# A change to a kernel

A Trainium2 kernel in raw Bass. Each change is traced through the code before it is run; then its result is given, and at the end why.

## The inputs

From the reference program:

~~~python
D_MODEL = 2048
BATCH = 1
SEQ = 256
DEPTH = 2
N_MIXERS = 2
N_LAYERS_A = (DEPTH + 1) // 2
N_LAYERS_B = DEPTH // 2
DSA_PATTERNS = ((128, 1), (512, 4), (2048, 16))
DSA_GROUPS = len(DSA_PATTERNS)
DSA_HEADS = 16
DSA_HEAD_DIM = 128
DSA_WIDTH = DSA_HEADS * DSA_HEAD_DIM
DSA_BLOCK = 128
DSA_IN = 3 * DSA_GROUPS * DSA_WIDTH + DSA_WIDTH
MLA_HEADS = 16
MLA_Q_RANK = 512
MLA_KV_RANK = 512
MLA_NOPE = 128
MLA_ROPE = 64
MLA_V = 128
MLA_WIDTH = MLA_HEADS * MLA_V
MLA_IN = MLA_Q_RANK + MLA_KV_RANK + MLA_ROPE + MLA_WIDTH
MLA_QBLOCK = 128
ROPE_THETA = 10000.0
RMS_EPS = 1e-6
LN_EPS = 1e-5
DEEPNORM_ALPHA = (2 * DEPTH) ** 0.25
DEEPNORM_BETA = (8 * DEPTH) ** -0.25
CHUNK = 64
EPS = 1e-6
NEG = -1e30
CONV_K = 4
HD_A = 128
W_A = D_MODEL // 2
H_A = W_A // HD_A
LOOKBACK = 8
BAND = (LOOKBACK + 1) * CHUNK
REL_MAX = 256
H_B = 4
W_B = D_MODEL // 2
HD_B = W_B // H_B
FORGET_BIAS = 3.0
W_C = D_MODEL // 2
N_BLK_C = 8
BLK_C = W_C // N_BLK_C
C_RG = 8.0
HD_D = 128
def setup_inputs(seed=0):
    out = dict(first_inputs(seed))
    for name, value in second_inputs(seed + 1).items():
        if name != "x":
            out[name + "_2"] = value
    return out
def setup_inputs(seed=0):
    import zlib
    import numpy as np
    out = dict(_drawn_inputs(seed))
    spreads = {}
    factors = {'mla_q_norm': 8.0,
     'mla_kv_norm': 8.0,
     'ev_qn_gain_2': 8.0,
     'ev_kn_gain_2': 8.0,
     'ev_rel_bias_2': 4.734,
     'od_conv_c_b_2': 4.293,
     'od_gate_b_2': 6.961,
     'od_onorm_2': 3.558}
    for name, (base, spread) in spreads.items():
        noise = np.random.default_rng([zlib.crc32(name.encode()), seed]).standard_normal(out[name].shape)
        drawn = base * np.exp(spread * noise) if base else spread * noise
        out[name] = jnp.asarray(drawn.astype(out[name].dtype))
    for name, factor in factors.items():
        out[name] = (out[name] * factor).astype(out[name].dtype)
    return out
~~~

## The kernel

This version passes the check below. Parts that the changes do not touch are left out, as marked.

~~~python
from contextlib import ExitStack
import math
import numpy as np
import concourse.bass as bass
import concourse.mybir as mybir
F32 = mybir.dt.float32
F32R = mybir.dt.float32r
I32 = mybir.dt.int32
ALU = mybir.AluOpType
ACT = mybir.ActivationFunctionType
AX = mybir.AxisListType
P = 128
D = 2048
S = 256
TB = S // P
KT = D // P
N = 512
# ... lines 18 to 26 left out
AHEAD = 3
# ... lines 28 to 34 left out
class Marks:
    def __init__(self, sem, names):
        self.sem, self.n, self.names = sem, 0, []
        for name in names.split():
            name, _, k = name.partition("*")
# ... lines 40 to 42 left out
    def up(self, name):
        assert self.names[self.n % len(self.names)] == name, (name, self.names[self.n % len(self.names)])
        self.n += 1
        return self.sem, 1
    def at(self, turn, name):
        return self.sem, turn * len(self.names) + self.place[name] + 1
    def all(self, turns):
        return self.sem, turns * len(self.names)
def run(side):
    for _ in side:
        pass
def turns(n):
    for _ in range(n):
# ... lines 56 to 100 left out
    for _ in side:
        for _ in range(n):
# ... lines 103 to 112 left out
def build_program(nc, a, out, layers=(0, 1, 2, 3)):
    assert tuple(layers) == (0, 1, 2, 3)
    ctx = ExitStack()
    with ctx:
# ... lines 117 to 120 left out
        def sem(name):
            return ctx.enter_context(nc.semaphore(name))
        raw = sb("raw", [P, 4, 4, N])
        whi = sb("whi", [P, 4, 2, N], F32R)
        wlo = sb("wlo", [P, 4, 2, N], F32R)
# ... lines 126 to 142 left out
        ps = ctx.enter_context(nc.psum_tensor("ps", [P, 8, N], F32))
        class Carve:
            def __init__(self, at=0):
                self.at = at
            def __call__(self, *shape):
# ... lines 148 to 151 left out
                if len(shape) > 1:
                    names = "abcd"[:len(shape)]
                    ap = ap.rearrange(f"p ({' '.join(names)}) -> p {' '.join(names)}", **dict(zip(names, shape)))
# ... lines 155 to 163 stand in the diff
            [sem("gw_in"), sem("alog_in"), sem("dtb_in"), sem("onorm_in")]
        const = marks("const", "zero ident ones nhalf")
        setup_d = marks("setup_d", "zero vec")
        setup_p = marks("setup_p", "vec")
        rope_d = marks("rope_d", "pos ang*2 k0 k1 r*3 lim rc gt sub end")
        rope_a, rope_p = marks("rope_a", "raw tab"), marks("rope_p", "tab")
        m0_g = marks("m0_g", "iota zero first0 first1 band0 band1 same1 same2")
        m0_d = marks("m0_d", "bits0 low0 high0 bits1 low1 high1")
        xt_p, xt_a, xt_d = marks("xt_p", "t"), marks("xt_a", "hi"), marks("xt_d", "lo")
        yt_p, yt_a, yt_d = marks("yt_p", "t"), marks("yt_a", "hi"), marks("yt_d", "lo")
# ... lines 174 to 190 left out
        ct_p, ct_a, ct_d = marks("ct_p", "t"), marks("ct_a", "hi"), marks("ct_d", "lo")
        e1_a = marks("e1_a", "out*4")
        p1_d, p1_g = marks("p1_d", "t r"), marks("p1_g", "cos")
        c2_d = marks("c2_d", "gq copy bias0 bias1")
        c2_g = marks("c2_g", "zero low high ones sel one")
        e2_a, e2_d = marks("e2_a", "q v tanh"), marks("e2_d", "gate")
        p2_a, p2_g, p2_p = marks("p2_a", "v sq copy*2"), marks("p2_g", "pow"), marks("p2_p", "turn*2")
# ... lines 198 to 307 left out
        class L3:
# ... lines 309 to 314 left out
            sp, sp1, sp2, tmp8, hgb = c(8), c(8), c(8), c(8), c(16)
# ... lines 316 to 342 left out
        places, at = {}, 0
        for name, _, n in rows:
# ... lines 345 to 349 left out
        GAINS = {2: "ev", 3: "od"}
        tokens = [slice(tb * P, (tb + 1) * P) for tb in range(TB)]
        def head_scales(h):
# ... lines 353 to 359 stand in the diff
            return n, [(lambda r, s=s: r[:, 2 * s:2 * s + 2, 0:n],
                        w[2 * pairs[2 * j + s] * P:2 * (pairs[2 * j + s] + 1) * P, c0:c0 + n]
                        .rearrange("(t p) n -> p t n", p=P)) for s in range(2)]
# ... lines 363 to 366 left out
        def by_block(w, c0, j):
            return N, [(lambda r, s=s: block_half(r[:, 2 * s:2 * s + 2]),
                        w[(8 * j + 4 * s) * P:(8 * j + 4 * s + 4) * P, c0:c0 + HALF].rearrange("(t p) n -> p t n", p=P))
# ... lines 370 to 375 stand in the diff
                            w[:, 2 * p * n + c:2 * p * n + c + m].rearrange("(t p) c -> p t c", p=P)) for o, c, m in places]
        def all_rows(w, c0, n):
            return n, [(lambda r, s=s: whole_half(r[:, 2 * s:2 * s + 2], n),
# ... lines 379 to 383 left out
        def few_high(h, n):
            return flat(whi[:, h % 4])[:, 0:16 * low_at(n)].rearrange("p (t n) -> p t n", t=8)[:, :, 0:n]
        def few_low(h, n):
            return flat(whi[:, h % 4])[:, 0:16 * low_at(n)].rearrange("p (t n) -> p t n", t=8)[:, :, low_at(n):low_at(n) + n]
        def few_both(h, n):
            return flat(whi[:, h % 4])[:, 0:16 * low_at(n)].rearrange("p (t n) -> p t n", t=8)[:, :, 0:low_at(n) + n]
# ... lines 390 to 413 left out
        def weights():
            for pair in range(8):
                cols = [pair * HALF + (3 * g + t) * D for g, t in L0.BLOCKS]
                for c in cols[0:6]:
                    yield from (by_block(L0.w, c, j) for j in range(2))
                for n in (6, 8):
                    yield from (by_columns(L0.w, cols[n:n + 2], j) for j in range(4))
            yield from last_weights(L0.w_out, 0)
            yield from (by_rows(L1.w, 0, N, j) for j in range(4))
            yield all_rows(L1.w, 1024, 64)
            for c0 in (512, *(1088 + N * s for s in range(4))):
                yield from (by_rows(L1.w, c0, N, j) for j in range(4))
            for quad in range(4):
                for p in range(2):
                    yield by_heads(L1.wq, 2 * quad + p, L1.QH)
                    yield by_heads(L1.wkv, 2 * quad + p, L1.KH)
            yield from last_weights(L1.w_out, 1)
            for pair in range(4):
                for t in (0, 2):
                    cols = [pair * HALF + t * L2.W, pair * HALF + (t + 1) * L2.W]
                    yield from (by_columns(L2.w, cols, j) for j in range(4))
                    if pair + t == 0:
                        yield all_rows(L2.w, 9 * L2.W, 8)
            for s in range(2):
                yield from (by_rows(L2.w, 8 * L2.W + s * N, N, j) for j in range(4))
            for head in range(4):
                for t in (4, 6):
                    cols = [head * HALF + t * L2.W, head * HALF + (t + 1) * L2.W]
                    yield from (by_columns(L2.w, cols, j) for j in range(4))
            yield from last_weights(L2.w_out, 2)
            yield all_rows(L3.w, 6 * L3.W, 16)
            for c0 in (0, N):
                yield from (by_rows(L3.w, c0, N, j) for j in range(4))
            for half in range(2):
                for pair in (2 * half, 2 * half + 1):
                    cols = [pair * HALF + 2 * L3.W, pair * HALF + 3 * L3.W]
                    yield from (by_columns(L3.w, cols, j) for j in range(4))
                    if pair == 2 * half:
                        yield from (by_rows(L3.w, 4 * L3.W + half * N, N, j) for j in range(4))
            for c0 in (L3.W, L3.W + N, 5 * L3.W, 5 * L3.W + N):
                yield from (by_rows(L3.w, c0, N, j) for j in range(4))
            yield from last_weights(L3.w_out, 3)
        nothing = iter(())
        widths = [n for n, _ in weights()]
        loaded = [0] * 4
# ... lines 459 to 471 stand in the diff
                if u >= 4:
                    sp.wait_ge(lo_done, 2 * (u - 4) + 2)
                for dst, src in halves:
                    sp.dma_start(dst(raw[:, u % 4]), src).then_inc(raw_in[u % 4], 16)
                if u == 3:
                    sp.dma_start(small[:, 8:8 + TB].bitcast(I32), a["positions"][0].rearrange("(p t) -> p t", t=TB),
                                 allow_slow_non_contiguous=True).then_inc(tab_in[0], 16)
                    sp.dma_start(L0.inv, row(a["inv_freq"], 96)).then_inc(tab_in[1], 16)
                if u == 8:
                    sp.wait_ge(*setup_d.at(0, "zero"))
                    for name, src, n in rows:
                        g, o = places[name] // P, places[name] % P
                        sp.dma_start(vrows[o:o + n, g, :], src).then_inc(vec_in, 16)
                if u in ROWS_AT:
                    q = ROWS_AT.index(u)
                    sp.wait_ge(*xt_p.at(7, "t"))
                    sp.dma_start(x[:, :, q * N:(q + 1) * N],
                                 a["x"][0].rearrange("(t p) d -> p t d", p=P)[:, :, q * N:(q + 1) * N]).then_inc(rows_in[q], 16)
            out_rows = out[0].rearrange("(t p) d -> p t d", p=P)
            for q in range(3):
                sp.wait_ge(*add_d.at(3, f"add{q}"))
                sp.dma_start(out_rows[:, :, q * N:(q + 1) * N], x[:, :, q * N:(q + 1) * N]).then_inc(x_out[q], 16)
            for tb in range(TB):
                sp.wait_ge(*add_d.at(3, f"add{3 + tb}"))
                sp.dma_start(out_rows[:, tb, 3 * N:D], x[:, tb, 3 * N:D]).then_inc(x_out[3 + tb], 16)
            for n in range(5):
                sp.wait_ge(x_out[n], 16)
        def tensor(pe):
            half = [0]
            def unit(side, k0, n, bank, start, stop, fine=False, then=None):
                for s in range(2):
                    h = half[0]
                    pe.wait_ge(lo_done, h + 1)
                    for l in range(2):
                        k = k0 + 2 * s + l
                        hi, lo = whi[:, h % 4, l, 0:n], wlo[:, h % 4, l, 0:n]
                        for tb in range(TB):
                            o = ps[:, bank + tb, 0:n]
                            pe.matmul(o, xh[:, k, tokens[tb]], hi, start=start and s + l == 0, stop=False)
                            pe.matmul(o, xh[:, k, tokens[tb]], lo, start=False, stop=False)
                            m = pe.matmul(o, xl[:, k, tokens[tb]], hi, start=False, stop=stop and s + l == 2)
                            if l == 1 and tb == TB - 1:
                                m.then_inc(half_done, 1)
# ... lines 515 to 519 left out
                    if s == 1 and then is not None:
                        then()
                    if not fine:
                        next(side, None)
            def block_by_rows(side, bank, wait_x):
# ... lines 525 to 535 stand in the diff
                                if k:
                                    pe.matmul(ps[:, bank + c, 0:S], lo[:, t, cols], xh[:, k, :], start=False, stop=False)
# ... lines 538 to 545 stand in the diff
                        half[0] += 1
                        next(side, None)
            def few_columns(side, n, bank, layer=None, between=None):
                for s in range(2):
                    h = half[0]
                    pe.wait_ge(lo_done, h + 1)
                    both_, hi = few_both(h, n), few_high(h, n)
                    for t in range(8):
                        k = 8 * s + t
                        if layer is not None and k % 2 == 0:
                            pe.wait_ge(*xt_d.at(8 * layer + k // 2, "lo"))
# ... lines 557 to 561 left out
                        if t == 7:
                            m.then_inc(half_done, 1)
# ... lines 564 to 566 left out
                    if s == 0 and between is not None:
# ... lines 568 to 571 left out
            def four(bank, src):
                for i in range(4):
                    m = pe.transpose(ps[:, bank, i * P:(i + 1) * P], src(i // 2, i % 2), ident[:, :])
                return m
            def keep_warm(n, bank):
                for _ in range(n):
# ... lines 578 to 584 stand in the diff
                    four(4 + g % 4, lambda l, tb: x[:, tb, (2 * g + l) * P:(2 * g + l + 1) * P]).then_inc(*xt_p.up("t"))
            def first_slab(layer):
                keep_warm(14, 7)
                turn_x(layer, (0,))
                keep_warm(6, 7)
                for g in range(8):
                    h = half[0]
                    pe.wait_ge(*xt_d.at(8 * layer + g, "lo"))
                    pe.wait_ge(lo_done, h + 1)
                    for l in range(2):
                        k = 2 * g + l
                        hi, lo = whi[:, h % 4, l], wlo[:, h % 4, l]
                        for tb in range(TB):
                            o = ps[:, tb, :]
                            pe.matmul(o, xh[:, k, tokens[tb]], hi, start=k == 0, stop=False)
                            pe.matmul(o, xh[:, k, tokens[tb]], lo, start=False, stop=False)
                            m = pe.matmul(o, xl[:, k, tokens[tb]], hi, start=False, stop=k == KT - 1)
                        if k == 0:
                            turn_x(layer, (1,))
                    m.then_inc(half_done, 1)
                    half[0] += 1
                    if g < 6:
                        turn_x(layer, (g + 2,))
            def turning_x(layer):
                def then(j):
                    return (lambda: turn_x(layer, (2 * j, 2 * j + 1))) if j < 3 else None
# ... lines 611 to 617 left out
            def turning_y(layer, ready):
                def then(j):
                    def turn():
                        for i in (2 * j, 2 * j + 1):
                            if i < EARLY[layer]:
                                if i >= 2:
                                    pe.wait_ge(*yt_d.at(8 * layer + i - 2, "lo"))
# ... lines 625 to 627 left out
            def last_unit(k0, bank):
                for tb in range(TB):
                    for s in range(2):
                        h = half[0] + s
                        pe.wait_ge(lo_done, h + 1)
                        for l in range(2):
                            k = k0 + 2 * s + l
                            hi, lo = whi[:, h % 4, l], wlo[:, h % 4, l]
# ... lines 636 to 639 left out
                        if tb:
                            m.then_inc(half_done, 1)
# ... lines 642 to 644 left out
            def last_product(layer, side, free, rest, ended, fine=False):
# ... lines 646 to 652 left out
                pe.wait_ge(*yt_d.at(8 * layer + EARLY[layer] - 1, "lo"))
                for u, (s, m) in enumerate(LAST_UNITS):
                    if u < 3 or u == 6:
                        pe.wait_ge(*yt_d.at(8 * layer + 2 * m + 1, "lo"))
# ... lines 657 to 681 left out
            def tables():
# ... lines 683 to 687 left out
                pe.wait_ge(*rope_a.at(0, "raw"))
# ... lines 689 to 695 left out
            def heads0(pair):
                yield
                for hh in range(2):
                    def scores():
                        for tb in range(TB):
                            for g in range(3):
                                q, k = L0.qk[:, 2 * g, hh, tokens[tb]], L0.qk[:, 2 * g + 1, hh, tokens[tb] if g else slice(0, S)]
                                o = slice((1 + g) * P, (2 + g) * P) if g else slice(0, S)
# ... lines 704 to 715 left out
                    if hh == 0:
                        pe.wait_ge(*p0_d.at(pair, "r5"))
                    yield from attend(2 * pair + hh, scores, turned, pv, 3, hh == 1)
# ... lines 719 to 728 stand in the diff
                    if s >= 2:
                        pe.wait_ge(*s0_d.at(pair, f"sum{s - 2}"))
                    elif pair:
# ... lines 732 to 738 left out
            last_product(0, heads0(7), [yt_d.at(5, "lo"), e0_a.all(8)], [], [hd_d.at(15, "fin")])
            def norms():
                pe.wait_ge(*rope_a.at(0, "raw"))
# ... lines 742 to 746 left out
            def unit_of_heads(side, kind):
                for s in range(2):
                    h = half[0]
                    pe.wait_ge(lo_done, h + 1)
                    for l in range(2):
                        k = 4 * kind + 2 * s + l
                        first, last = s + l == 0, s + l == 2
                        for g in range(2 if kind else 3):
                            o = ps[:, 2 * kind + g // 2, g % 2 * S:(g % 2 + 1) * S]
                            hi, lo = whi[:, h % 4, l, g * P:(g + 1) * P], wlo[:, h % 4, l, g * P:(g + 1) * P]
                            pe.matmul(o, hi, xh[:, k, :], start=first and g != 1, stop=False)
                            pe.matmul(o, lo, xh[:, k, :], start=False, stop=False)
                            m = pe.matmul(o, hi, xl[:, k, :], start=False, stop=last and g != 0)
                        if kind:
                            hi, lo = whi[:, h % 4, l, S:N], wlo[:, h % 4, l, S:N]
                            for tb in range(TB):
                                o = ps[:, 3, tb * S:(tb + 1) * S]
                                pe.matmul(o, xh[:, k, tokens[tb]], hi, start=first and tb == 0, stop=False)
                                pe.matmul(o, xh[:, k, tokens[tb]], lo, start=False, stop=False)
                                m = pe.matmul(o, xl[:, k, tokens[tb]], hi, start=False, stop=last and tb == 1)
                        if l == 1:
                            m.then_inc(half_done, 1)
# ... lines 769 to 801 left out
            def turning_c(s):
                def turn():
                    pe.wait_ge(*la_d.at(0, "norm"))
                    pe.wait_ge(*la_a.at(0, "rows"))
                    for g in range(2):
                        if s:
                            pe.wait_ge(*ct_d.at(g, "lo"))
                        four(4 + g, lambda l, tb: L1.cc[:, s, tb, (2 * g + l) * P:(2 * g + l + 1) * P]).then_inc(*ct_p.up("t"))
                return turn if s < 2 else None
            def early_y():
                yield from turns(3)
                for i in range(4):
                    if i:
                        pe.wait_ge(*yt_d.at(8 + i - 1, "lo"))
# ... lines 816 to 823 left out
            for quad in range(4):
# ... lines 825 to 831 left out
                for p in range(2):
                    for kind in range(2):
                        if p or quad:
                            pe.wait_ge(*e1_a.at(quad - 1 + p, f"out{2 * (1 - p) + kind}"))
                        else:
                            pe.wait_ge(*g1_a.at(2 + kind, "tanh"))
                            pe.wait_ge(*ct_d.at(1 + 2 * kind, "lo"))
# ... lines 839 to 869 left out
            def gate_vectors():
# ... lines 871 to 875 left out
                for name, src, o in (("rli", L2.li, 0), ("rlf", L2.lf, S)):
                    pe.transpose(ps[0:4, 7, o:o + P], src[:, 0], ident[:, :])
                    pe.transpose(ps[0:4, 7, o + P:o + S], src[:, 1], ident[:, :]).then_inc(*mg_p.up(name))
                yield from turns(5)
                pe.wait_ge(*mg_d.at(0, "e"))
                for name, src, o in (("acol", L2.ra, 0), ("ecol", L2.rb, 8)):
                    pe.transpose(ps[:, 7, o:o + 4], src[0:4, 0:P], ident[0:4, 0:4])
                    pe.transpose(ps[:, 7, o + 4:o + 8], src[0:4, P:S], ident[0:4, 0:4]).then_inc(*mg_p.up(name))
# ... lines 884 to 1067 left out
            pe.wait_ge(*xt_d.at(8 * 3 + 4, "lo"))
            few_columns(nothing, 16, Q, 3, between=lambda: turn_x(3, (6, 7)))
# ... lines 1070 to 1073 left out
                pe.wait_ge(*free[n])
                project(side, N, 2 * (n % 2), fine=True,
                        then=turning_y(3, [[z3_d.at(2, "z")], [], [], [], [z3_d.at(2, "mul")], []]) if n == 11 else None)
            last_product(3, side, [yt_d.at(29, "lo"), z3_d.at(3, "z")], [], [z3_d.at(3, "mul")], fine=True)
# ... lines 1078 to 1092 stand in the diff
            def unit_of_heads(side, then):
                next(side, None)
                split(half[0] + AHEAD)
                half[0] += 1
                next(side, None)
                split(half[0] + AHEAD)
# ... lines 1099 to 1102 left out
            def unit(side, fine=False, then=None):
                for s in range(2):
                    for step in range(3 if fine else 1):
                        if step == (1 if fine else 0):
                            split(half[0] + AHEAD)
# ... lines 1108 to 1111 left out
                    if s == 1 and then is not None:
# ... lines 1113 to 1115 left out
            def few_columns(side, between=None):
                for s in range(2):
                    split(half[0] + AHEAD)
                    for _ in range(4):
                        next(side, None)
                    half[0] += 1
                    if s == 0 and between is not None:
# ... lines 1123 to 1126 left out
            def turn_x(layer, groups=range(8)):
                for g in groups:
                    act.wait_ge(*xt_p.at(8 * layer + g, "t"))
                    if layer < 2:
                        m = act.copy(xh[:, 2 * g:2 * g + 2, :], ps[:, 4 + g % 4, :].rearrange("p (l t) -> p l t", l=2))
                    else:
                        for l in range(2):
                            k = 2 * g + l
                            m = act.activation(xh[:, k, :], ps[:, 4 + g % 4, l * S:(l + 1) * S], ACT.Copy,
                                               scale=vcol(GAINS[layer], 1, k))
                    m.then_inc(*xt_a.up("hi"))
# ... lines 1138 to 1141 left out
            def turn_y(layer, i):
                place, bank = y_place(layer, i)
                act.wait_ge(*yt_p.at(8 * layer + i, "t"))
                act.copy(in_order(layer, xh, place), turned_back(layer, bank)).then_inc(*yt_a.up("hi"))
# ... lines 1146 to 1183 left out
            def attend(h, parts, scale, pt, tbank, gap, last):
# ... lines 1185 to 1193 left out
                act.copy(pt, tbank).then_inc(*hd_a.up("pt"))
# ... lines 1195 to 1197 left out
            def gate(turn, src, c, scratch, half_scale=None):
                if half_scale is None:
                    act.activation(y[:, :, c], src, ACT.Copy, scale=0.5).then_inc(*g1_a.up("half"))
                    if turn:
                        act.wait_ge(*g1_d.at(turn - 1, "gate"))
                    act.activation(scratch, src, ACT.Tanh, scale=0.5).then_inc(*g1_a.up("tanh"))
# ... lines 1204 to 1224 left out
            def table_rows(tb):
                if tb == 0:
                    act.wait_ge(*rope_d.at(0, "end"))
                for hf in range(2):
                    sg = 1.0 if hf == 0 else -1.0
                    o = slice(hf * 64, hf * 64 + 64)
                    act.activation(L0.cosr[:, tb, o], L0.rc[:, tb, 0:64], ACT.Sin)
                    act.activation(L0.sinr[:, tb, o], L0.r[:, tb, 0:64], ACT.Sin, scale=sg)
                    o = slice(hf * 32, hf * 32 + 32)
                    act.activation(cosb[:, tb, o], L0.rc[:, tb, 64:96], ACT.Sin)
                    m = act.activation(sinb[:, tb, o], L0.r[:, tb, 64:96], ACT.Sin, scale=sg)
                if tb == 1:
                    m.then_inc(*rope_a.up("raw"))
            def tables():
# ... lines 1239 to 1244 left out
                act.copy(L0.cosa, ps[:, 6, 0:S])
                act.copy(L0.sina, ps[:, 6, S:N]).then_inc(*rope_a.up("tab"))
# ... lines 1247 to 1249 left out
            def heads0(pair):
# ... lines 1251 to 1253 left out
                for g in range(3):
                    m = act.copy(L0.vb[:, g], L0.h[:, 6 + g])
# ... lines 1256 to 1261 left out
                    yield from attend(2 * pair + hh, [L0.sm[:, 0], L0.sm[:, 1]], P ** -0.5, flat(L0.pt),
                                      flat4[:, 0:TB * N], 3, hh == 1)
            def beside0(pair, tables_):
# ... lines 1265 to 1274 stand in the diff
                    b = bank0(s)
                    if s < 6:
                        unit(side)
                        unit(side)
                        act.wait_ge(half_done, half[0])
                        if pair:
                            act.wait_ge(*p0_d.at(pair - 1, f"r{s}"))
                        act.copy(L0.h[:, s], ps[:, b:b + 2, 0:S]).then_inc(*e0_a.up(f"out{s}"))
                        continue
                    project(side, then=turning_y(0) if pair + s == 14 else None)
                    act.wait_ge(half_done, half[0])
                    if s == 6:
                        act.copy(L0.h[:, 6:8].rearrange("p b t c -> p t b c"),
                                 ps[:, b:b + 2, :].rearrange("p t (b c) -> p t b c", b=2)).then_inc(*e0_a.up("out6"))
                    else:
                        if pair:
                            act.wait_ge(*p0_d.at(pair - 1, "z"))
                        act.copy(L0.h[:, 8], ps[:, b:b + 2, 0:HALF])
# ... lines 1293 to 1295 left out
            def norms():
                act.wait_ge(*la_p.at(0, "tab"))
                for e in range(2):
                    for dst, o in ((L1.cost, 0), (L1.sint, S)):
                        m = act.copy(dst[64 * e:64 * e + 64].rearrange("p (i b) -> p i b", b=TB),
# ... lines 1301 to 1319 left out
            act.wait_ge(half_done, half[0])
            act.copy(L1.cc[:, 0], ps[:, 0:2, :]).then_inc(*la_a.up("out0"))
            few_columns(nothing)
            act.wait_ge(half_done, half[0])
            act.copy(L1.kr[0:64], ps[0:64, Q, 0:S])
            act.copy(L1.krl[0:64], ps[64:P, Q, 0:S]).then_inc(*la_a.up("rows"))
            project(nothing)
            act.wait_ge(half_done, half[0])
            act.copy(L1.cc[:, 1], ps[:, 2:4, :]).then_inc(*la_a.up("out2"))
# ... lines 1329 to 1343 left out
            for slab in range(4):
                project(side, then=turning_c if slab == 3 else None)
                act.wait_ge(half_done, half[0])
# ... lines 1347 to 1349 left out
            for quad in range(4):
# ... lines 1351 to 1357 left out
                for p in range(2):
                    for kind in range(2):
                        def evict():
                            act.wait_ge(half_done, half[0])
# ... lines 1362 to 1377 left out
            def attention2(pair):
# ... lines 1379 to 1381 left out
                act.copy(L2.v, L2.hv).then_inc(*p2_a.up("v"))
# ... lines 1383 to 1385 left out
                for n, (dst, g) in enumerate(((L2.qt, L2.gq), (L2.kt, vcol("kn", 1)))):
                    act.wait_ge(*p2_p.at(pair, f"turn{n}"))
                    act.activation(dst, ps[:, Q + 2 + n, :].rearrange("p (h t) -> p h t", h=2), ACT.Copy, scale=g) \
                        .then_inc(*p2_a.up(f"copy{n}"))
# ... lines 1390 to 1406 left out
            def mlstm(head):
# ... lines 1408 to 1411 left out
                act.copy(L2.va[:, :, 0:256], L2.hvo[:, :, 0:256]).then_inc(*p4_a.up("v"))
                for n, dst in enumerate((L2.mqt, L2.mkt)):
                    act.wait_ge(*p4_p.at(head, f"turn{n}"))
                    act.activation(dst, ps[:, Q + n, :].rearrange("p (k t) -> p k t", k=2), ACT.Copy,
                                   scale=256 ** -0.5 if n == 0 else 1.0).then_inc(*p4_a.up(f"copy{n}"))
# ... lines 1417 to 1426 left out
            act.wait_ge(half_done, half[0])
            act.copy(L2.grow[0:8], ps[0:8, Q, 0:S])
            act.copy(L2.growl[0:8], ps[32:40, Q, 0:S]).then_inc(*mg_a.up("rows"))
            for pair in range(4):
                side = attention2(pair - 1) if pair else later(2, gate_vectors())
                if pair:
                    project(side)
                    act.wait_ge(half_done, half[0])
# ... lines 1435 to 1440 left out
                act.wait_ge(half_done, half[0])
# ... lines 1442 to 1451 left out
            for s in range(2):
                project(side)
                act.wait_ge(half_done, half[0])
# ... lines 1455 to 1458 left out
            for head in range(4):
                side = mlstm(head - 1) if head else nothing
                project(side)
                act.wait_ge(half_done, half[0])
# ... lines 1463 to 1466 left out
                act.wait_ge(half_done, half[0])
# ... lines 1468 to 1475 left out
            def lru(pair):
# ... lines 1477 to 1483 left out
                act.copy(v.cp[:, :, L3.PAD:], ps[:, b, :].rearrange("p (n t) -> p n t", n=2)).then_inc(*rg_a[i].up("cp"))
# ... lines 1485 to 1518 left out
            def delta(pair):
# ... lines 1520 to 1528 left out
                def first_tap(n):
                    kind, dst = kinds[n]
# ... lines 1531 to 1560 left out
                act.copy(v.TRN[:, 1], ps[:, b, :]).then_inc(*da.up("st"))
                yield from to(56)
                act.wait_ge(*dp.at(r, "mt"))
                act.copy(flat(v.Mt), ps[:, b, :]).then_inc(*da.up("mt0"))
                for l in range(1, 7):
                    yield from to(56 + 6 * l)
                    act.wait_ge(*dp.at(r, f"t{l}"))
                    act.copy(flat(v.Mt), ps[:, b, :]).then_inc(*da.up(f"mt{l}"))
                    if l < 6:
                        yield from to(58 + 6 * l)
                        act.wait_ge(*dp.at(r, f"d{l}"))
                        act.copy(flat(v.M), ps[:, b + 1, :]).then_inc(*da.up(f"m{l}"))
# ... lines 1573 to 1595 left out
            few_columns(nothing, lambda: turn_x(3, (6, 7)))
            act.wait_ge(half_done, half[0])
            act.copy(L3.rdec[0:16], ps[0:16, Q, 0:S])
            act.copy(L3.rlow[0:16], ps[32:48, Q, 0:S]).then_inc(*dg_a.up("rows"))
# ... lines 1600 to 1622 left out
            for n, (arrived, which) in enumerate(((arrived_x, 0), (arrived_x, 1), (arrived_qk, 0), (arrived_v, 0), (arrived_qk, 1),
                                                  (arrived_qk, 2), (arrived_v, 1), (arrived_qk, 3), (arrived_z, 0),
                                                  (arrived_z, 1), (arrived_z, 2), (arrived_z, 3))):
                project(side, fine=True, then=turning_y(3) if n == 11 else None)
                act.wait_ge(half_done, half[0])
                arrived(which, 2 * (n % 2))
            last_product(3, side, fine=True)
# ... lines 1630 to 1636 stand in the diff
                hi = whi[:, h % 4, :, 0:n] if n > FEW else few_high(h, n)
                dve.tensor_tensor(wlo[:, h % 4, :, 0:n] if n > FEW else few_low(h, n),
                                  whole_half(raw[:, h // 2 % 4, 2 * (h % 2):2 * (h % 2) + 2], n),
                                  hi.bitcast(F32), ALU.subtract).then_inc(lo_done, 1)
            def unit_of_heads(side):
                next(side, None)
                split(half[0] + AHEAD)
                half[0] += 1
                next(side, None)
                split(half[0] + AHEAD)
# ... lines 1647 to 1649 left out
            def unit(side, fine=False, then=None):
                for s in range(2):
                    for step in range(3 if fine else 1):
                        if step == (2 if fine else 0):
                            split(half[0] + AHEAD)
# ... lines 1655 to 1658 left out
                    if s == 1 and then is not None:
# ... lines 1660 to 1662 left out
            def few_columns(side, between=None):
                for s in range(2):
                    split(half[0] + AHEAD)
                    for _ in range(4):
                        next(side, None)
                    half[0] += 1
                    if s == 0 and between is not None:
# ... lines 1670 to 1673 left out
            def turn_x(layer, groups=range(8)):
                for g in groups:
                    dve.wait_ge(*xt_a.at(8 * layer + g, "hi"))
                    if layer < 2:
                        m = dve.tensor_tensor(xl[:, 2 * g:2 * g + 2, :], ps[:, 4 + g % 4, :].rearrange("p (l t) -> p l t", l=2),
                                              xh[:, 2 * g:2 * g + 2, :].bitcast(F32), ALU.subtract)
                    else:
                        for l in range(2):
                            k = 2 * g + l
                            m = dve.scalar_tensor_tensor(out=xl[:, k, :], in0=ps[:, 4 + g % 4, l * S:(l + 1) * S],
                                                         scalar=vcol(GAINS[layer], 1, k), in1=xh[:, k, :].bitcast(F32),
                                                         op0=ALU.mult, op1=ALU.subtract)
                    m.then_inc(*xt_d.up("lo"))
# ... lines 1687 to 1690 left out
            def turn_y(layer, i):
                place, bank = y_place(layer, i)
                dve.wait_ge(*yt_a.at(8 * layer + i, "hi"))
                dve.tensor_tensor(in_order(layer, xl, place), turned_back(layer, bank),
                                  in_order(layer, xh, place).bitcast(F32), ALU.subtract).then_inc(*yt_d.up("lo"))
# ... lines 1696 to 1703 left out
            def last_product(layer, side, alpha, fine=False):
# ... lines 1705 to 1711 left out
                def add(q):
                    b = out_bank(q)
                    c = slice(q * N, (q + 1) * N)
                    dve.wait_ge(half_done, half[0])
# ... lines 1716 to 1723 left out
                def last_add(tb):
# ... lines 1725 to 1729 left out
                    else:
                        dve.wait_ge(half_done, half[0])
# ... lines 1732 to 1835 left out
            def angles():
# ... lines 1837 to 1846 left out
                dve.tensor_scalar(L0.kk, L0.kk, magic, None, ALU.subtract).then_inc(*rope_d.up("k1"))
# ... lines 1848 to 1886 left out
            def rope0(pair):
                for n in range(6):
# ... lines 1889 to 1897 left out
                    for a_, b_ in ((slice(0, 64), slice(64, P)), (slice(64, P), slice(0, 64))):
# ... lines 1899 to 1917 left out
                        return m
                    parts = [(ps[:, Q + tb, :], L0.mask[:, tb], L0.sm[:, tb]) for tb in range(TB)]
                    yield from attend(2 * pair + hh, parts, P ** -0.5, fin, 3, hh == 1)
# ... lines 1921 to 1930 stand in the diff
                    if s < 6:
                        unit(side)
                        unit(side)
# ... lines 1934 to 1996 left out
            def turning_c(s):
                def turn():
                    for g in range(2):
# ... lines 2000 to 2005 left out
                        m.then_inc(*ct_d.up("lo"))
# ... lines 2007 to 2058 left out
            def gate_vectors():
# ... lines 2060 to 2079 left out
                dve.tensor_tensor_scan(L2.rb[0:4], L2.rone[0:4], L2.rlf[0:4], 0.0, ALU.mult, ALU.subtract).then_inc(*mg_d.up("scan"))
                dve.wait_ge(*mg_d.at(0, "scan"))
                dve.tensor_tensor(L2.ra[0:4], L2.rli[0:4], L2.rb[0:4], ALU.subtract).then_inc(*mg_d.up("diff"))
# ... lines 2083 to 2143 left out
            m.then_inc(*c2_d.up("copy"))
            dve.wait_ge(*c2_d.at(0, "copy"))
# ... lines 2146 to 2204 left out
            def delta(pair):
# ... lines 2206 to 2209 left out
                KINDS = (("q", v.QT), ("k", v.KT), ("v", v.VT))
                def conv(n, j):
                    kind, dst = KINDS[n]
# ... lines 2213 to 2216 left out
                def silu(n):
                    kind, dst = KINDS[n]
# ... lines 2219 to 2284 left out
                dve.tensor_tensor(v.u[:, :, 1], v.u[:, :, 1], two(b + 1), ALU.subtract).then_inc(*dd.up("a10"))
# ... lines 2286 to 2308 left out
            def delta_gates():
# ... lines 2310 to 2314 left out
                dve.tensor_scalar(L3.sp, lam, -1.0, 0.0, ALU.mult, ALU.max).then_inc(*c3_d.up("relu"))
# ... lines 2316 to 2329 left out
                dve.tensor_tensor(L3.gg, L3.gg, L3.gtmp, ALU.add).then_inc(*dg_d.up("sp"))
                dve.wait_ge(*dg_d.at(0, "sp"))
# ... lines 2332 to 2337 left out
                for tb in range(TB):
                    dve.tensor_tensor_scan(L3.rdec[0:8, tokens[tb]], L3.rone[0:8, tokens[tb]], L3.rg[0:8, tokens[tb]], 0.0,
                                           ALU.mult, ALU.subtract).then_inc(*dg_d.up(f"dec{tb}"))
# ... lines 2341 to 2346 left out
                dve.tensor_tensor(L3.sp, L3.sp, L3.tmp8, ALU.add).then_inc(*c3_d.up("sp"))
                dve.wait_ge(*c3_d.at(0, "sp"))
                dve.tensor_scalar(L3.sp1, L3.sp, -4.0, None, ALU.mult).then_inc(*c3_d.up("sp1"))
                dve.tensor_scalar(L3.sp2, L3.sp, -8.0, None, ALU.mult).then_inc(*c3_d.up("sp2"))
                dve.wait_ge(*c3_d.at(0, "sp2"))
                dve.tensor_scalar(L3.sp, L3.sp, 4.0, None, ALU.mult).then_inc(*c3_d.up("sp4"))
# ... lines 2353 to 2389 left out
        def gpsimd(pool):
# ... lines 2391 to 2402 left out
            for tb in range(TB):
                m = L0.mask[:, tb, 0:S].rearrange("p (b k) -> p b k", b=TB)
                pool.affine_select(out=m, in_=m, compare_op=ALU.is_ge, fill=NEG, base=tb,
                                   pattern=[[-1, TB], [-2, P]], channel_multiplier=2).then_inc(*m0_g.up(f"first{tb}"))
            for tb in range(TB):
                m = L0.mask[:, tb, 0:S].rearrange("p (b k) -> p b k", b=TB)
                pool.wait_ge(*m0_g.at(0, f"first{tb}"))
# ... lines 2410 to 2516 left out
        def _(eng):
            tensor(eng)
        @block.scalar
        def _(eng):
            scalar(eng)
        @block.vector
        def _(eng):
            vector(eng)
        @block.gpsimd
        def _(eng):
            gpsimd(eng)
        @block.sync
        def _(eng):
# ... lines 2530 to 2548 left out
~~~

## The check

Each version is built for the chip and then run in the instruction-level simulator with its race detector on. The run must end, and the outputs must be finite and agree with the reference within bounds. A version can fail by a data race, a semaphore race, a deadlock, NaN or inf, wrong values, a read of memory that it has not written, or a refusal by the build. The simulator fills memory that was never written with NaN and refuses most reads of bytes that still belong to an earlier tile.

## Change 1, to the kernel above

~~~diff
--- before.py
+++ after.py
@@ -155,9 +155,10 @@
                 return ap
         raw_in = [sem(f"raw_in{j}") for j in range(4)]
         hi_done, lo_done, half_done = sem("hi_done"), sem("lo_done"), sem("half_done")
-        x_in = [sem(f"x_in{q}") for q in range(4)]
+        x_in = [sem(f"x_in{g}") for g in range(8)]
         rows_in = [sem(f"rows_in{q}") for q in range(4)]
-        first_in = [sem(f"first_in{h}") for h in range(4)]
+        first_in = [sem(f"first_in{g}") for g in range(8)]
+        first_hi, first_lo = sem("first_hi"), sem("first_lo")
         x_out = [sem(f"x_out{q}") for q in range(5)]
         vec_in, tab_in = sem("vec_in"), [sem("pos_in"), sem("inv_in")]
         ln_in, l2_in, l3_in = [sem("lng_in"), sem("lnb_in")], [sem("relb_in"), sem("ifb_in")], \
@@ -353,7 +354,7 @@
             return [small[:, 16 + 8 * (h % 4) + 2 * i:18 + 8 * (h % 4) + 2 * i] for i in range(4)]
         def x_there(layer, g):
             if layer == 0:
-                return x_in[g // 2], 16 * TB
+                return x_in[g], 16
             return ln_d.at(layer - 1, f"x{g}") if layer < 3 else add_d.at(2, f"add{(0, 1, 2, 4)[g // 2]}")
         flat4 = ps[:, Q:Q + 4, :].rearrange("p b n -> p (b n)")
         def by_rows(w, c0, n, j, pairs=IN_ORDER):
@@ -370,6 +371,9 @@
                        for s in range(2)]
         def block_half(v):
             return flat(v).rearrange("p (t n) -> p t n", n=HALF)
+        def first_piece(tile, g):
+            h = g // 2
+            return block_half(tile[:, h] if tile is not raw else raw[:, h // 2, 2 * (h % 2):2 * (h % 2) + 2])[:, 2 * (g % 2):2 * (g % 2) + 2]
         def by_heads(w, p, n):
             places = [(e * P, e * n, P) for e in range(2)] + [(S + e * (n - P), e * n + P, n - P) for e in range(2)]
             return 2 * n, [(lambda r, o=o, m=m: r[:, :, o:o + m],
@@ -459,13 +463,11 @@
         for n_, (_, parts_) in enumerate(weights()):
             loaded.append(loaded[n_] + (16 * len(parts_) if n_ >= 2 else 0))
         def sync(sp):
-            first = [half_ for _, halves in list(weights())[0:2] for half_ in halves]
-            for q in range(4):
-                for tb in range(TB):
-                    sp.dma_start(x[:, tb, q * N:(q + 1) * N],
-                                 a["x"][0].rearrange("(p t) d -> p t d", t=TB)[:, tb, q * N:(q + 1) * N]).then_inc(x_in[q], 16)
-                dst, src = first[q]
-                sp.dma_start(dst(raw[:, q // 2]), src).then_inc(first_in[q], 16)
+            first = [src for _, halves in list(weights())[0:2] for _, src in halves]
+            for g in range(8):
+                c = slice(g * S, (g + 1) * S)
+                sp.dma_start(x[:, :, c], a["x"][0].rearrange("(p t) d -> p t d", t=TB)[:, :, c]).then_inc(x_in[g], 16)
+                sp.dma_start(first_piece(raw, g), first[g // 2][:, 2 * (g % 2):2 * (g % 2) + 2]).then_inc(first_in[g], 16)
             for u, (_, halves) in enumerate(weights()):
                 if u < 2:
                     continue
@@ -525,11 +527,16 @@
                 for u in range(2):
                     for s in range(2):
                         h = half[0]
-                        if wait_x:
-                            pe.wait_ge(*xt_d.at(2 * h + 1, "lo"))
-                        pe.wait_ge(lo_done, h + 1)
+                        if not wait_x:
+                            pe.wait_ge(lo_done, h + 1)
                         hi, lo = block_half(whi[:, h % 4]), block_half(wlo[:, h % 4])
                         for t in range(4):
+                            g = 2 * h + t // 2
+                            if wait_x and t % 2 == 0:
+                                pe.wait_ge(*xt_d.at(g, "lo"))
+                                pe.wait_ge(lo_done if t else first_lo, h + 1)
+                            if wait_x and h == 0 and t == 1:
+                                turn_x(0, (1,))
                             k = 8 * u + 4 * s + t
                             for c in range(2):
                                 cols = slice(c * P, (c + 1) * P)
@@ -538,8 +545,8 @@
                                 m = pe.matmul(ps[:, bank + c, :], hi[:, t, cols], xx[:, :, k, :], start=k == 0, stop=k == KT - 1)
                                 if k == 0:
                                     m = pe.matmul(ps[:, bank + c, 0:S], lo[:, t, cols], xh[:, k, :], start=False, stop=False)
-                            if wait_x and t == 1 and h < 2:
-                                turn_x(0, (2 * h + 4, 2 * h + 5))
+                            if wait_x and t % 2 and g < 6:
+                                turn_x(0, (g + 2,))
                             if t == 1:
                                 next(side, None)
                         m.then_inc(half_done, 1)
@@ -578,7 +585,7 @@
                     pe.matmul(ps[:, bank, 0:P], ident[:, :], ident[:, :], start=True, stop=True)
             def turn_x(layer, groups=range(8)):
                 for g in groups:
-                    if layer in (1, 2) or g % 2 == 0:
+                    if layer < 3 or g % 2 == 0:
                         pe.wait_ge(*x_there(layer, g))
                     if g >= 4:
                         pe.wait_ge(*xt_d.at(8 * layer + g - 4, "lo"))
@@ -719,10 +726,9 @@
             def beside0(pair, tables_):
                 return beside(paced(heads0(pair - 1), 3) if pair else tables_, 54, paced(rope0(pair), 3))
             pe.wait_ge(*const.at(0, "ident"))
-            keep_warm(10, 3)
-            turn_x(0, (0, 1))
-            keep_warm(4, 3)
-            turn_x(0, (2, 3))
+            keep_warm(7, 3)
+            turn_x(0, (0,))
+            keep_warm(7, 3)
             for pair in range(8):
                 side = beside0(pair, tables())
                 for s in range(8):
@@ -1078,15 +1084,11 @@
         def scalar(act):
             half = [0]
             def split(h):
-                if h >= 2 * len(widths):
+                if not 4 <= h < 2 * len(widths):
                     return
                 u = h // 2
-                if h < 4:
-                    act.wait_ge(first_in[h], 16)
-                else:
-                    act.wait_ge(raw_in[u % 4], loaded[u + 4])
-                if h >= 4:
-                    act.wait_ge(half_done, h - 3)
+                act.wait_ge(raw_in[u % 4], loaded[u + 4])
+                act.wait_ge(half_done, h - 3)
                 n = widths[u]
                 act.copy(whi[:, h % 4, :, 0:n] if n > FEW else few_high(h, n),
                          whole_half(raw[:, u % 4, 2 * (h % 2):2 * (h % 2) + 2], n)).then_inc(hi_done, 1)
@@ -1265,10 +1267,15 @@
                 return beside(paced(heads0(pair - 1), 3) if pair else tables_, 54, paced(rope0(pair), 3))
             act.wait_ge(*const.at(0, "ones"))
             act.activation(small[:, 10:11], ones[:, 0:1], ACT.Sin)
-            for h in range(AHEAD):
-                turn_x(0, (2 * h, 2 * h + 1))
-                split(h)
-            turn_x(0, (6, 7))
+            def piece(g):
+                act.wait_ge(first_in[g], 16)
+                act.copy(first_piece(whi, g), first_piece(raw, g)).then_inc(hi_done if g % 2 else first_hi, 1)
+            for g in range(2):
+                turn_x(0, (g,))
+                piece(g)
+            for g in range(2, 8):
+                piece(g)
+                turn_x(0, (g,))
             for pair in range(8):
                 side = beside0(pair, tables())
                 for s in range(8):
@@ -1630,7 +1637,7 @@
         def vector(dve):
             half = [0]
             def split(h):
-                if h >= 2 * len(widths):
+                if not 4 <= h < 2 * len(widths):
                     return
                 dve.wait_ge(hi_done, h + 1)
                 n = widths[h // 2]
@@ -1921,10 +1928,16 @@
             def beside0(pair, tables_):
                 return beside(paced(heads0(pair - 1), 3) if pair else tables_, 54, paced(rope0(pair), 3))
             dve.memset(vrows, 0.0).then_inc(*setup_d.up("zero"))
-            for h in range(AHEAD):
-                turn_x(0, (2 * h, 2 * h + 1))
-                split(h)
-            turn_x(0, (6, 7))
+            def piece(g):
+                dve.wait_ge(hi_done if g % 2 else first_hi, g // 2 + 1)
+                dve.tensor_tensor(first_piece(wlo, g), first_piece(raw, g), first_piece(whi, g).bitcast(F32), ALU.subtract) \
+                    .then_inc(lo_done if g % 2 else first_lo, 1)
+            for g in range(2):
+                turn_x(0, (g,))
+                piece(g)
+            for g in range(2, 8):
+                piece(g)
+                turn_x(0, (g,))
             for pair in range(8):
                 side = beside0(pair, tables())
                 for s in range(8):
~~~

### Trace

1. The diff in order.
 - Semaphores: `x_in` and `first_in` go from 4 to 8 each, and `first_hi`, `first_lo` are new.
 - `x_there`: layer 0 waits on `x_in[g]` for 16.
 - `first_piece(tile, g)`: a new view of half of a half-unit in `raw`, `whi` or `wlo`.
 - `sync`: eight x loads of 256 columns, each followed by a weight piece.
 - `block_by_rows`: waits per two k tiles, with `turn_x` interleaved.
 - PE `turn_x`: the wait condition becomes `layer < 3 or g % 2 == 0`.
 - PE prologue: seven warm matmuls, group 0, then seven more.
 - ACT and DVE `split`: return for h < 4. Their prologues call `turn_x` and `piece` for g = 0..7.

2. Do the new views name the right bytes? `block_half` flattens [P,2,512] to 1024 and splits it as t=4, n=256. For g=0, h=0: `raw[:, 0, 0:2]`, t 0:2. For g=3, h=1: `raw[:, 0, 2:4]`, t 2:4. For g=7, h=3: `raw[:, 1, 2:4]`, t 2:4. For `whi` and `wlo` the view is `tile[:, h]` with h 0..3, which is the slot `whi[:, h % 4]` that PE reads. The sources are four [P,4,256] patterns from `by_block`, two per unit. `first[g // 2][:, 2 * (g % 2):...]` picks two of the four row tiles, shape [P,2,256], equal to the destination. All eight pieces together cover units 0 and 1 exactly once.

3. Does each x load cover what PE reads? Load g writes `x[:, :, 256g:256g+256]` for both tb and adds 16 to its own `x_in[g]`. `turn_x` group g reads columns (2g+l)*128 for l=0,1, the same 256. With `layer < 3` every g of layer 0 now waits, so odd groups, formerly covered by the even group's shared semaphore, are covered too. Layers 1 and 2 still always wait, and layer 3 keeps the even rule.

4. Counts. ACT `piece(g)`: even g raises `first_hi` to 1..4, odd g raises `hi_done` to 1..4. DVE waits for `g // 2 + 1` on the matching one: g=0 `first_hi` 1, g=3 `hi_done` 2, g=7 `hi_done` 4. Its own increments run `first_lo` 1..4 and `lo_done` 1..4. The next `split(4)` waits `hi_done` 5 and produces `lo_done` 5, so the numbering continues. Each counter has one incrementing engine, so no wait can be met by a foreign increment.

5. Is half 3 split twice or never? `unit` calls `split(half[0] + AHEAD)`; with half 0 that is h=3, which now returns because pieces 6 and 7 did it. At half 1 it is h=4, with `raw_in[2]` and `half_done` 1. `loaded` omits u < 2 as before, so `raw_in` is undisturbed by the `first_in` loads.

6. PE by hand. Index: g = 2h + t//2 and k = 8u+4s+t with h = 2u+s, so k//2 = g. h=0,t=0: waits `xt_d` group 0 and `first_lo` 1. t=1: `turn_x(0,(1,))` first, then matmul k=1, then group 2. t=2: waits group 1 and `lo_done` 1. t=3: group 3 afterwards. h=1 issues groups 4 and 5, h=2 issues 6 and 7. h=3 (g=6,7) waits `first_lo` 4, then `lo_done` 4, and issues none. Groups go out 0..7, the order of the marks.

7. Can these block each other? ACT runs turn 0, piece 0, turn 1, piece 1, piece 2, turn 2, piece 3, turn 3, and so on; DVE likewise. Group 1 goes out after PE needs only turn 0 and piece 0. Group 2 follows with no further wait on ACT or DVE. Group 3 needs turn 1 and piece 1, both ahead of turn 2. Group 4 needs turn 2 and piece 2. Group 7 needs turn 5 and piece 5. Every need is earlier in ACT and DVE order than the group that it releases. The prologue has no cycle.

8. Does a side generator on PE block before group 7? `next(side)` now runs about five times before group 7, against two earlier. PE `tables()` waits for `rope_a` "raw", which ACT gives only after its prologue, that is after turn 7. The lines before that wait (683 to 687) are left out, so the step at which it falls is not printed. ACT reaches `table_rows` through its own side, after DVE's long angle chain, so an early PE wait would already stall PE. This stays a residual risk; no printed line shows a failure.

9. PSUM. Groups use banks 4 + g%4. Group 4 reuses bank 4 and waits `xt_d` of group 0; ACT and DVE reads of one bank are chained by `xt_a`. Warm matmuls write bank 3. The slab writes `bank` and `bank + 1`, whose value for s=0 is in an omitted line, but transposes already ran inside that accumulation before the change. The `start` at k==0 clears its own bank only, as the Trainium skill's PSUM page gives the zero region, so group 1's transpose in bank 5 harms a slab elsewhere not at all.

10. Slot reuse. `sync` refills `raw[0]` at u=4 after `lo_done` 2, which is piece 3 on DVE. Piece 2 signals only `first_lo`, and is earlier on the same queue; the skill calls VectorE's queue strict FIFO, and this file relies on a last instruction's increment covering earlier ones, as `m.then_inc` in `turn_x` for layers 2 and 3. ACT's reads of `raw` precede DVE's through `first_hi` and `hi_done`. `whi[0]` is rewritten by `split(4)` after `half_done` 1, placed on the final matmul of h=0; matmuls complete in program order. `wlo[0]` follows through `hi_done` 5.

11. Does the later x overwrite race? The row reload waits `xt_p.at(7, "t")`; PE has then waited all eight `x_in` and finished all transposes. Group 7 depends only on prologue loads, so `sync` cannot hang there.

12. Build limits. No tile is added; ten semaphores are. The total is not printed. Operands keep their kinds: F32 copy to F32R on ACT, bitcast subtract on DVE.

13. Forecast: the riskiest new access is PE's read of `whi`/`wlo` for t=0,1 of each of the first four halves. It is closed by `pe.wait_ge(lo_done if t else first_lo, h + 1)` behind DVE's wait on `first_hi`. What remains is the unseen place of the PE `tables` wait and the semaphore total. A pass is expected.

Verdict before the run: it passes the check (chance of passing: 83 in 100).

### Result

The version passed the check.

## Why change 1 passed

A near version failed with a data race:

~~~text
PsumBankConflict: PSUM bank conflict (core 0): Activation READ(ps) and the earlier PE WRITE(ps) both use PSUM bank 4, partitions 0-31, and nothing orders them: the earlier instruction is PE instruction #62 and engine Activation is only synchronized with PE instructions through #50.
Prior Instruction I-127 :  PE Matmult out=[dt.float32@ps_set+2432:[[4096, 128], [1, 128]]] in=[dt.float32@ident_set:[[128, 128], [1, 128]], dt.float32@x_set+3200:[[4096, 128], [1, 128]]] start_tensor_calc=True stop_tensor_calc=True is_transpose=True tile_size=(128, 128) tile_position=(0, 0)  update:S[xt_p]++1
[cut]
~~~

From that version to this one:

~~~diff
--- before.py
+++ after.py
@@ -536,5 +536,5 @@
                                 pe.wait_ge(*xt_d.at(g, "lo"))
                                 pe.wait_ge(lo_done if t else first_lo, h + 1)
-                            if wait_x and h + t == 1:
+                            if wait_x and h == 0 and t == 1:
                                 turn_x(0, (1,))
                             k = 8 * u + 4 * s + t
~~~

The change is most easily broken in the order of layer 0's transposes on PE. ACT names a group only by a count: `act.wait_ge(*xt_p.at(8 * layer + g, "t"))` asks `xt_p` for g + 1, so each group must go out once, in order. The prologue issues group 0, `if wait_x and h == 0 and t == 1` issues group 1, and `if wait_x and t % 2 and g < 6` issues 2 to 7.

In the near version, `h + t == 1` holds at h=0, t=1 and again at h=1, t=0. The second call turns group 1 again before group 4 goes out. `xt_p` then reads 5 after groups 0, 1, 2, 3, 1, which meets ACT's wait for group 4.

The message fits. Output offset 2432 is 4·512 + 384, the last quarter of bank 4. Input offset 3200 is 2048 + 9·128, so tb 1 and k 9, group 4's last transpose. Activation reads bank 4 while synchronized only to an earlier PE instruction.

`Marks.up` does not object, because `xt_p` has the single name "t". The counting rule comes from the code and the bank conflict from the message. The Trainium skill's PSUM page also makes a ScalarE read against a TensorE write in one bank and quadrant an error.

The trace in hindsight. The forecast was right. Step 6 decided it: its hand run gives "Groups go out 0..7, the order of the marks", the property that the near version breaks. Step 9 adds that ACT and DVE reads of one bank are chained.



Step 8 rested on left-out lines, the place where PE `tables()` waits for `rope_a`; its count of five `next(side)` calls before group 7 against two earlier recounts correctly. Step 9 left the value of `bank` open, and step 12 the semaphore total. The pass settles these three for the build and the simulator: no hang, no conflict, no refusal. A chip run is not run.

To carry over. When a change spreads the producer's calls over loop indices and the consumer waits by count, enumerate every index pair that meets the condition and check that each group is signalled once and in order, since one extra increment releases a later group's reader early.
